# A change to a kernel

A Trainium2 kernel in Tile for eight cores. Each change is traced through the code before it is run; then its result is given, and at the end why.

## The inputs

From the reference program:

~~~python
D_MODEL = 1024
BATCH = 1
SEQ = 1024
DEPTH = 1
CHUNK = 64
D_MIX = D_MODEL
D_A = D_MIX // 2
H_A = 4
C_A = D_A // H_A
MIX_BLOCK = 128
D_B = D_MIX - D_A
HEAD_DIM = 64
H_B = D_B // HEAD_DIM
KV_B = 2
GQA = H_B // KV_B
WINDOW = 128
WIN_CHUNKS = WINDOW // CHUNK
N_BUCKETS = 32
MAX_DISTANCE = 128
IN_WIDTH = 2 * D_A + D_B + 2 * KV_B * HEAD_DIM
D_FF = -(-8 * D_MODEL // (3 * 256)) * 256
EPS = 1e-6
NEG = -1e30
kernel_name = "hybrid_sgu_swa_sink_t5_trunk"
_drawn_inputs = setup_float32
def setup_float32(seed: int = 0) -> dict:
    key = jax.random.key(0)
    ks = jax.random.split(key, 18)
    f32 = jnp.float32
    nrm = lambda k, shape, s: jax.random.normal(k, shape, f32) * s
    return {
        "x": nrm(ks[0], (BATCH, SEQ, D_MODEL), 1.0),
        "mix_norm_g": 1.0 + nrm(ks[1], (DEPTH, D_MODEL), 0.05),
        "w_in": nrm(ks[2], (DEPTH, D_MODEL, IN_WIDTH), D_MODEL ** -0.5),
        "sgu_ln_g": 1.0 + nrm(ks[3], (DEPTH, D_A), 0.05),
        "sgu_ln_b": nrm(ks[4], (DEPTH, D_A), 0.02),
        "sgu_w": nrm(ks[5], (DEPTH, H_A, MIX_BLOCK, MIX_BLOCK), MIX_BLOCK ** -0.5),
        "sgu_b": 1.0 + nrm(ks[6], (DEPTH, H_A, MIX_BLOCK), 0.1),
        "sinks": nrm(ks[7], (DEPTH, H_B), 0.5),
        "rel_bias": nrm(ks[8], (N_BUCKETS, H_B), 0.5),
        "group_norm_g": 1.0 + nrm(ks[9], (DEPTH, D_MIX), 0.05),
        "w_out": nrm(ks[10], (DEPTH, D_MIX, D_MODEL), D_MIX ** -0.5),
        "ffn_norm_g": 1.0 + nrm(ks[11], (DEPTH, D_MODEL), 0.05),
        "w_gate": nrm(ks[12], (DEPTH, D_MODEL, D_FF), D_MODEL ** -0.5),
        "w_up": nrm(ks[13], (DEPTH, D_MODEL, D_FF), D_MODEL ** -0.5),
        "w_down": nrm(ks[14], (DEPTH, D_FF, D_MODEL), D_FF ** -0.5),
        "final_norm_g": 1.0 + nrm(ks[15], (D_MODEL,), 0.05),
    }
def setup_float32(seed=0):
    import zlib
    import numpy as np
    out = dict(_drawn_inputs(seed))
    spreads = {}
    factors = {'sgu_ln_g': 11.454, 'sgu_ln_b': 27.865, 'sinks': 46.696, 'sgu_b': 3.105}
    for name, (base, spread) in spreads.items():
        noise = np.random.default_rng([zlib.crc32(name.encode()), seed]).standard_normal(out[name].shape)
        drawn = base * np.exp(spread * noise) if base else spread * noise
        out[name] = __import__('jax').numpy.asarray(drawn.astype(out[name].dtype))
    for name, factor in factors.items():
        out[name] = (out[name] * factor).astype(out[name].dtype)
    return out
def setup_inputs():
    return {k: jnp.asarray(v).astype(jnp.bfloat16) for k, v in setup_float32(0).items()}
~~~

## The kernel

This version passes the check below.

~~~python
import math
import ml_dtypes
import numpy as np
from concourse import bass, mybir
from concourse.libnrt import PhysicalAddress, get_dma_mask_from_physical, logical_to_physical_core_id
BF = mybir.dt.bfloat16
F32 = mybir.dt.float32
POOL = mybir.EngineType.Pool
ACTF = mybir.ActivationFunctionType
ALU = mybir.AluOpType
AX = mybir.AxisListType
EPS = 1e-6
NF = 11
def input_shard_spec():
    return {
        "w_gate": (None, None, "hbm"),
        "w_up": (None, None, "hbm"),
        "w_down": (None, None, "hbm"),
        "final_norm_g": ("hbm",),
    }
def core_of(arm, rank):
    log = arm.logical - arm.logical % 8 + rank
    pa = PhysicalAddress.from_phys(logical_to_physical_core_id(log, arm.node_id_4), arm.node_id_4)
    return pa, get_dma_mask_from_physical(arm.pa.phys, pa.phys)
def bucket(rel):
    n = abs(rel)
    if n < 8:
        v = n
    else:
        v = 8 + int(np.float32(np.log(np.float32(n) / np.float32(8))) / np.float32(math.log(16)) * np.float32(8))
        v = min(v, 15)
    return v + (16 if rel > 0 else 0)
def tables():
    bf = ml_dtypes.bfloat16
    tab = np.zeros((128, 448), np.float32)
    tab[:, 0:128] = np.eye(128)
    for q in range(128):
        tab[63 - q % 64, 128 + q] = 1.0
    tab[64, 128:192] = 1.0
    for s in range(191):
        tab[bucket(s - 127), 256 + s] = 8.0
    mask = np.zeros((8, 8, 128), np.float32)
    mask[0, :, :64] = -1e30
    blocks = np.zeros((4, 512), np.float32)
    for h in range(4):
        blocks[h, h * 128:(h + 1) * 128] = 1.0
    return {k: np.ascontiguousarray(v.astype(bf)) for k, v in
            dict(const=tab, mask=mask.reshape(8, 1024), blocks=blocks).items()}
def kernel(tc, ins, outs):
    nc = tc.nc
    out = outs[0]
    groups = [list(range(8))]
    tab = {k: nc.inline_tensor(v, name="tab_" + k) for k, v in tables().items()}
    pid = nc.partition_id()
    h = nc.snap(pid % 2)
    prev = (pid + 7) % 8
    with (
        tc.sbuf_pool(name="sb", bufs=1) as sb,
        tc.psum_pool(name="acc", bufs=6) as pacc,
        tc.psum_pool(name="ptr", bufs=2) as ptr,
        tc.tile_pool(name="dr", bufs=1, space=bass.MemoryType.DRAM) as dr,
    ):
        def S(name, shape, dt=BF, tag=None):
            return sb.tile(shape, dt, name=name, tag=tag or name)
        def acc(name, shape=(128, 512), dt=F32):
            return pacc.tile(list(shape), dt, name=name, tag="acc")
        def trp(name, shape):
            return ptr.tile(list(shape), BF, name=name, tag="tr")
        eps_t = S("eps_t", [128, 1], F32)
        nc.vector.memset(eps_t[:], EPS)
        x = ins["x"][0]
        win = ins["w_in"][0].rearrange("(k p) c -> p k c", p=128)
        const = S("const", [128, 448])
        nc.sync.dma_start(out=const[:], in_=tab["const"][:, :])
        ident = const[:, 0:128]
        flip = const[0:65, 128:256]
        onehot = const[0:32, 256:448]
        rb = S("rb", [32, 8])
        nc.gpsimd.dma_start(out=rb[:], in_=ins["rel_bias"][:, :])
        xo = S("xo", [128, 1024])
        nc.sync.dma_start(out=xo[:], in_=x[bass.ds(pid * 128, 128), :])
        xh = S("xh", [64, 1024])
        nc.sync.dma_start(out=xh[:], in_=x[bass.ds(prev * 128 + 64, 64), :])
        vec = S("vec", [24, 128])
        nc.gpsimd.dma_start(out=vec[0:8, :], in_=ins["mix_norm_g"][0].rearrange("(a b) -> a b", b=128))
        nc.gpsimd.dma_start(out=vec[8:16, :], in_=ins["group_norm_g"][0].rearrange("(a b) -> a b", b=128))
        nc.gpsimd.dma_start(out=vec[16:24, :], in_=ins["ffn_norm_g"][0].rearrange("(a b) -> a b", b=128))
        wkv = S("wkv", [128, 8, 256])
        nc.sync.dma_start(out=wkv[:], in_=win[:, :, 1536:1792])
        wq = S("wq", [128, 8, 512])
        nc.sync.dma_start(out=wq[:, 0:4, :], in_=win[:, 0:4, 1024:1536])
        biasu = S("biasu", [65, 8, 128])
        tsb = S("tsb", [8, 192])
        td = dr.tile([8, 192], BF, name="td")
        wva = S("wva", [128, 8, 512])
        wz = S("wz", [128, 512])
        nc.vector.memset(wz[:], 0.0)
        warm = S("warm", [128, 1], F32)
        nc.scalar.activation(warm[:], eps_t[:], ACTF.Sqrt)
        def spin(n, name):
            t = acc(name)
            for _ in range(n):
                nc.tensor.matmul(t[:], wz[:, 0:128], wz[:], start=True, stop=True)
        spin(4, "spin0")
        tps = acc("tps", [8, 192])
        nc.tensor.matmul(tps[:], rb[:], onehot, start=True, stop=True)
        nc.vector.tensor_copy(tsb[:], tps[:])
        nc.sync.dma_start(out=td[:], in_=tsb[:])
        nc.sync.dma_start(out=wq[:, 4:8, :], in_=win[:, 4:8, 1024:1536])
        nc.sync.dma_start(out=wva[:, 0:4, :], in_=win[:, 0:4, 512:1024])
        tda = td[:]
        nc.sync.dma_start(out=biasu[0:64, :, :], in_=bass.AP(tda.tensor, tda.offset, [[1, 64], [192, 8], [1, 128]]))
        nc.sync.dma_start(out=biasu[64:65, :, :].rearrange("p a b -> p (a b)"), in_=tab["mask"][bass.ds(pid, 1), :])
        sink = S("sink", [128, 8])
        nc.sync.dma_start(out=sink[:], in_=ins["sinks"][0:1, :].to_broadcast([128, 8]))
        nc.sync.dma_start(out=wva[:, 4:8, :], in_=win[:, 4:8, 512:1024])
        sw = S("sw", [128, 4, 128])
        nc.gpsimd.dma_start(out=sw[:], in_=ins["sgu_w"][0].rearrange("h p q -> p h q"))
        sbt = S("sbt", [4, 128])
        nc.gpsimd.dma_start(out=sbt[:], in_=ins["sgu_b"][0])
        blocks = S("blocks", [4, 512])
        nc.gpsimd.dma_start(out=blocks[:], in_=tab["blocks"][:, :])
        wu = S("wu", [128, 8, 512])
        nc.sync.dma_start(out=wu[:, 0:4, :], in_=win[:, 0:4, 0:512])
        nc.sync.dma_start(out=wu[:, 4:8, :], in_=win[:, 4:8, 0:512])
        lng = S("lng", [128, 512])
        nc.sync.dma_start(out=lng[:], in_=ins["sgu_ln_g"][0:1, :].to_broadcast([128, 512]))
        lnb = S("lnb", [128, 512])
        nc.sync.dma_start(out=lnb[:], in_=ins["sgu_ln_b"][0:1, :].to_broadcast([128, 512]))
        wo = S("wo", [128, 8, 1024])
        wov = ins["w_out"][0].rearrange("(k p) c -> p k c", p=128)
        nc.sync.dma_start(out=wo[:, 4:8, :], in_=wov[:, 4:8, :])
        nc.sync.dma_start(out=wo[:, 0:4, 0:512], in_=wov[:, 0:4, 0:512])
        nc.sync.dma_start(out=wo[:, 0:4, 512:1024], in_=wov[:, 0:4, 512:1024])
        wgv = ins["w_gate"][0].rearrange("(k p) c -> p k c", p=128)
        wupv = ins["w_up"][0].rearrange("(k p) c -> p k c", p=128)
        chunks = [(0, 2), (2, 4), (4, 6), (6, 8), (8, 11)]
        wg, wup = [], []
        for i, (a, b) in enumerate(chunks):
            if i < 4:
                tg = S(f"wg{i}", [128, 8, (b - a) * 128])
                tu = S(f"wup{i}", [128, 8, (b - a) * 128])
            else:
                tg = S(f"wg{i}", [128, 8, 512], tag="wq")[:, :, 0:(b - a) * 128]
                tu = S(f"wup{i}", [128, 8, 512], tag="wva")[:, :, 0:(b - a) * 128]
            wg.append(tg)
            wup.append(tu)
        def load_chunk(i):
            a, b = chunks[i]
            nc.sync.dma_start(out=wg[i][:] if i < 4 else wg[i], in_=wgv[:, :, a * 128:b * 128])
            nc.sync.dma_start(out=wup[i][:] if i < 4 else wup[i], in_=wupv[:, :, a * 128:b * 128])
        load_chunk(0)
        wdn = [S(f"wdn{i}", [128, NF, 512]) for i in range(2)]
        gfin = S("gfin", [128, 512])
        gfin2 = S("gfin2", [128, 256])
        def load_rest():
            for i in range(1, len(chunks)):
                load_chunk(i)
            for i in range(2):
                row = h * 1408 if i == 0 else (1 - h) * 1408
                src = ins["w_down"][0][bass.ds(row, 1408), :].rearrange("(j p) c -> p j c", p=128)
                nc.sync.dma_start(out=wdn[i][:, 0:6, :], in_=src[:, 0:6, :])
                nc.sync.dma_start(out=wdn[i][:, 6:11, :], in_=src[:, 6:11, :])
            fg = ins["final_norm_g"][:].unsqueeze(0)
            nc.sync.dma_start(out=gfin[:], in_=fg.to_broadcast([128, 512]))
            for c in range(2):
                nc.sync.dma_start(out=gfin2[c * 64:(c + 1) * 64, :],
                                  in_=fg[:, c * 256:(c + 1) * 256].to_broadcast([64, 256]))
        gat0 = S("gat0", [128, 4, 2, 512])
        gat1 = S("gat1", [128, 2, 4, 2, 256])
        gst = S("gst", [128, 3, 4, 2], F32)
        h2T = S("h2T", [128, 2, 8, 128])
        res = S("res", [128, 2, 512])
        rbc = S("rbc", [128, 2, 128], F32)
        ones = S("ones", [128, 128], F32)
        nc.gpsimd.memset(ones[:], 1.0)
        gT = S("gT", [128, NF, 256])
        gP = S("gP", [128, NF, 256])
        nc.vector.memset(gat0[:].rearrange("p a b c -> p (a b c)").bitcast(F32), 1.0)
        nc.gpsimd.memset(gat1[:].rearrange("p q a b c -> p (q a b c)").bitcast(F32), 1.0)
        nc.vector.memset(gst[:], 1.0)
        fold = S("fold", [128, 128], F32)
        for c in range(2):
            nc.vector.tensor_tensor(fold[:, c * 64:(c + 1) * 64], ident[:, 0:64], ident[:, 64:128], ALU.add)
        mhalf = S("mhalf", [128, 4], F32)
        nc.vector.memset(mhalf[:], -0.5)
        scr = S("scr", [128, 1024])
        def rsqrt(name, src, width=1, scale=None, parts=128):
            t = S(name + "_e", [parts, width], F32)
            nc.vector.tensor_scalar(t[:], src, scale, EPS, ALU.mult, ALU.add)
            r = S(name + "_r", [parts, width], F32)
            nc.gpsimd.tensor_tensor(r[:], t[:], mhalf[0:parts, 0:width], ALU.pow)
            return r
        def x_norm(name, src, parts):
            ss = S(name + "_ss", [parts, 1], F32)
            nc.scalar.activation(scr[0:parts, :], src, ACTF.Square, accum_out=ss[:])
            rt = S(name + "_rt", [parts, 1], F32)
            nc.scalar.activation(rt[:], ss[:], ACTF.Sqrt, bias=eps_t[0:parts, :], scale=1.0 / 1024)
            r = S(name + "_r", [parts, 1], F32)
            nc.vector.reciprocal(r[:], rt[:])
            xn = S(name + "_n", [parts, 1024])
            nc.vector.tensor_scalar(xn[:], src, r[:], None, ALU.mult)
            return xn
        with (
            tc.collective(
                replica_groups=groups,
                shared_outs=[gat0[:], gat1[:], gst[:], h2T[:], rbc[:], res[:], gP[:]],
                sems=8,
            ) as cc,
            tc.manual_schedule(engines={mybir.EngineType.PE, mybir.EngineType.Activation, mybir.EngineType.DVE}),
        ):
            sem_h, sem_r, sem_g0, sem_g1, sem_g2, sem_o0, sem_o1, sem_o2 = cc.sems
            vps = trp("vps", [128, 24])
            nc.tensor.transpose(vps[:], vec[:], ident[0:24, 0:24])
            cols = S("cols", [128, 24])
            nc.vector.tensor_copy(cols[:], vps[:])
            def gcols(a, n, w):
                return cols[:, a:a + n].unsqueeze(2).to_broadcast([128, n, w])
            xon = x_norm("xo", xo[:], 128)
            xhn = x_norm("xh", xh[:], 64)
            nc.scalar.activation(warm[:], eps_t[:], ACTF.Exp)
            spin(4, "spin1")
            hT = S("hT", [128, 8, 192])
            for n in range(2):
                tp = trp(f"xoT{n}", [128, 4, 128])
                for k in range(4):
                    nc.tensor.transpose(tp[:, k, :], xon[:, (n * 4 + k) * 128:(n * 4 + k + 1) * 128], ident)
                nc.vector.tensor_tensor(hT[:, n * 4:n * 4 + 4, 64:192], tp[:], gcols(n * 4, 4, 128), ALU.mult)
            tph = trp("xhT", [128, 8, 64])
            for k in range(8):
                nc.tensor.transpose(tph[:, k, :], xhn[:, k * 128:(k + 1) * 128], ident[0:64, 0:64])
            nc.vector.tensor_tensor(hT[:, :, 0:64], tph[:], gcols(0, 8, 64), ALU.mult)
            vw = S("vw", [128, 2, 2, 65])
            nc.gpsimd.memset(vw[:], 1.0)
            def v_proj(c):
                vp = acc(f"vp{c}", [128, 128])
                for k in range(8):
                    nc.tensor.matmul(vp[:], hT[:, k, c * 64:c * 64 + 128], wkv[:, k, 128:256],
                                     start=(k == 0), stop=(k == 7))
                nc.scalar.copy(vw[:, c, :, 0:64], vp[:].rearrange("p (g d) -> p g d", g=2))
            v_proj(1)
            kps = acc("kps", [128, 192])
            for k in range(8):
                nc.tensor.matmul(kps[:], wkv[:, k, 0:128], hT[:, k, :], start=(k == 0), stop=(k == 7))
            kT = S("kT", [128, 2, 192])
            nc.vector.tensor_copy(kT[:, 0, :], kps[:])
            ksw = acc("ksw", [128, 192])
            for c in range(2):
                nc.tensor.matmul(ksw[c * 64:(c + 1) * 64, :], ident[:, (1 - c) * 64:(2 - c) * 64], kT[:, 0, :],
                                 start=True, stop=True, skip_group_check=True)
            nc.vector.tensor_copy(kT[:, 1, :], ksw[:])
            qT = S("qT", [128, 4, 128])
            for n in range(2):
                qps = acc(f"qps{n}", [128, 2, 128])
                for t in range(2):
                    for k in range(8):
                        c0 = (n * 2 + t) * 128
                        nc.tensor.matmul(qps[:, t, :], wq[:, k, c0:c0 + 128], hT[:, k, 64:192],
                                         start=(k == 0), stop=(k == 7))
                nc.vector.tensor_copy(qT[:, n * 2:n * 2 + 2, :], qps[:])
            L = [acc(f"L{r}", [128, 4, 128]) for r in range(2)]
            bview = biasu[:].rearrange("p (t r) c -> p r t c", r=2)
            sview = sink[:].rearrange("p (t r) -> p r t", r=2)
            for r in range(2):
                nc.tensor.matmul(L[r][:], flip, bview[:, r], start=True, stop=False, skip_group_check=True)
            for r in range(2):
                ps = slice(r * 64, (r + 1) * 64)
                for t in range(4):
                    for c in range(2):
                        nc.tensor.matmul(
                            L[r][c * 64:(c + 1) * 64, t, :], qT[ps, t, c * 64:(c + 1) * 64],
                            kT[ps, (t // 2) ^ r, c * 64:c * 64 + 128],
                            start=False, stop=(t == 3), skip_group_check=True)
            v_proj(0)
            mx = S("mx", [128, 2, 4], F32)
            m = S("m", [128, 2, 4], F32)
            nm = S("nm", [128, 2, 4], F32)
            sm = S("sm", [128, 2, 4], F32)
            p = S("p", [128, 8, 128])
            es = S("es", [128, 2, 4], F32)
            for r in range(2):
                nc.vector.reduce_max(mx[:, r, :], L[r][:], axis=AX.X)
                nc.vector.scalar_tensor_tensor(m[:, r, :], mx[:, r, :], 0.125, sview[:, r, :], ALU.mult, ALU.max)
                nc.vector.tensor_scalar(nm[:, r, :], m[:, r, :], -1.0, None, ALU.mult)
                for t in range(4):
                    hd = r * 4 + t
                    nc.scalar.activation(p[:, hd, :], L[r][:, t, :], ACTF.Exp,
                                         bias=nm[:, r, t:t + 1], scale=0.125)
            nc.vector.tensor_tensor(sm[:], sview, m[:], ALU.subtract)
            nc.scalar.activation(es[:], sm[:], ACTF.Exp)
            vaps = acc("vaps")
            for k in range(8):
                nc.tensor.matmul(vaps[:], hT[:, k, 64:192], wva[:, k, :], start=(k == 0), stop=(k == 7))
            vg = S("vg", [128, 512], F32)
            nc.scalar.activation(vg[:], vaps[:], ACTF.Gelu_apprx_tanh)
            pT = S("pT", [128, 8, 128])
            for r in range(2):
                ptp = trp(f"ptp{r}", [128, 4, 128])
                for t in range(4):
                    nc.tensor.transpose(ptp[:, t, :], p[:, r * 4 + t, :], ident)
                nc.vector.tensor_copy(pT[:, r * 4:(r + 1) * 4, :], ptp[:])
            den = S("den", [128, 8], F32)
            rden = S("rden", [128, 8], F32)
            yb = S("yb", [128, 512])
            for g in range(2):
                hs = slice(g * 4, g * 4 + 4)
                yps = acc(f"yps{g}", [128, 4, 65])
                for i in range(4):
                    hd = g * 4 + i
                    for c in range(2):
                        nc.tensor.matmul(yps[c * 64:(c + 1) * 64, i, :],
                                         pT[:, (hd % 2) * 4 + hd // 2, c * 64:(c + 1) * 64],
                                         vw[:, c, g, :], start=True, stop=True, skip_group_check=True)
                nc.vector.tensor_tensor(den[:, hs].rearrange("p (t r) -> p t r", r=2),
                                        yps[:, :, 64].rearrange("p (t r) -> p t r", r=2),
                                        es[:].rearrange("p r t -> p t r")[:, g * 2:g * 2 + 2], ALU.add)
                nc.vector.reciprocal(rden[:, hs], den[:, hs])
                nc.vector.tensor_tensor(yb[:, g * 256:(g + 1) * 256].rearrange("p (h c) -> p h c", c=64),
                                        yps[:, :, 0:64], rden[:, hs].unsqueeze(2).to_broadcast([128, 4, 64]), ALU.mult)
            st = S("st", [128, 6], F32)
            nc.vector.bn_stats(st[:], vg[:])
            mv = S("mv", [128, 2], F32)
            nc.vector.bn_aggr(mv[:], st[:])
            rln = rsqrt("ln", mv[:, 1:2], scale=1.0)
            yT = S("yT", [128, 8, 128])
            def transpose_group(base, name, src):
                t = trp(name, [128, 4, 128])
                for k in range(4):
                    nc.tensor.transpose(t[:, k, :], src[:, k * 128:(k + 1) * 128], ident)
                nc.vector.tensor_tensor(yT[:, base:base + 4, :], t[:], gcols(8 + base, 4, 128), ALU.mult)
            def group_rstd(name, src):
                ss = S(name + "_ss", [128, 1], F32)
                nc.scalar.activation(scr[:, 0:512], src, ACTF.Square, accum_out=ss[:])
                return rsqrt(name, ss[:], scale=1.0 / 512)
            swT = S("swT", [128, 4, 128])
            swp = trp("swp", [128, 4, 128])
            for k in range(4):
                nc.tensor.transpose(swp[:, k, :], sw[:, k, :], ident)
            nc.vector.tensor_copy(swT[:], swp[:])
            nc.vector.memset(swT[64:128, :, 0:64], 0.0)
            vn = S("vn", [128, 512], F32)
            nc.vector.scalar_tensor_tensor(vn[:], vg[:], mv[:, 0:1], lng[:], ALU.subtract, ALU.mult)
            vn3 = S("vn3", [128, 512])
            nc.vector.scalar_tensor_tensor(vn3[:], vn[:], rln[:], lnb[:], ALU.mult, ALU.add)
            ups = acc("ups")
            for k in range(8):
                nc.tensor.matmul(ups[:], hT[:, k, 64:192], wu[:, k, :], start=(k == 0), stop=(k == 7))
            ug = S("ug", [128, 512], F32)
            nc.scalar.activation(ug[:], ups[:], ACTF.Gelu_apprx_tanh)
            mixp = acc("mixp")
            nc.tensor.matmul(mixp[:], sbt[:], blocks[:], start=True, stop=False, skip_group_check=True)
            for k in range(4):
                nc.tensor.matmul(mixp[:, k * 128:(k + 1) * 128], swT[:, k, :], vn3[:, k * 128:(k + 1) * 128],
                                 start=False, stop=(k == 3), skip_group_check=True)
            transpose_group(4, "ybT", yb)
            rb_ = group_rstd("gb", yb[:])
            ya = S("ya", [128, 512])
            nc.vector.tensor_tensor(ya[:], mixp[:], ug[:], ALU.mult)
            transpose_group(0, "yaT", ya)
            ra_ = group_rstd("ga", ya[:])
            tmid = S("tmid", [128, 1024], F32)
            x1b = S("x1b", [128, 1024])
            ss2 = S("ss2", [128, 2], F32)
            opb = [acc(f"opb{n}") for n in range(2)]
            for n in range(2):
                sl = slice(n * 512, (n + 1) * 512)
                for k in range(4, 8):
                    nc.tensor.matmul(opb[n][:], yT[:, k, :], wo[:, k, sl], start=(k == 4), stop=(k == 7))
                nc.vector.scalar_tensor_tensor(tmid[:, sl], opb[n][:], rb_[:], xo[:, sl], ALU.mult, ALU.add)
            opa = [acc(f"opa{n}") for n in range(2)]
            for n in range(2):
                sl = slice(n * 512, (n + 1) * 512)
                for k in range(4):
                    nc.tensor.matmul(opa[n][:], yT[:, k, :], wo[:, k, sl], start=(k == 0), stop=(k == 3))
                nc.vector.scalar_tensor_tensor(x1b[:, sl], opa[n][:], ra_[:], tmid[:, sl], ALU.mult, ALU.add)
                nc.scalar.activation(scr[:, sl], x1b[:, sl], ACTF.Square, accum_out=ss2[:, n:n + 1])
                t = trp(f"h2T{n}", [128, 4, 128])
                for k in range(4):
                    c0 = (n * 4 + k) * 128
                    nc.tensor.transpose(t[:, k, :], x1b[:, c0:c0 + 128], ident)
                nc.vector.tensor_tensor(h2T[:, 0, n * 4:(n + 1) * 4, :], t[:], gcols(16 + n * 4, 4, 128), ALU.mult)
                if n == 0:
                    for t in wg[1:] + wup[1:] + wdn:
                        nc.vector.memset(t[0:1, 0, 0:1], 0.0)
                    load_rest()
            def to_partner(msgs, sem):
                for arm in tc.SwitchCoreId([POOL], n=128):
                    s = arm.logical % 2
                    pa, mask = core_of(arm, (arm.logical % 8) ^ 1)
                    for dst, src, buf in msgs(s):
                        cc.remote_dma(dst, src, remote_sem=sem, pid=pa.pnc, routing_id=pa.rid, dma_engine_mask=mask)
                    cc.wait_inc(sem, len(msgs(s)) * mask.bit_count(), acquire=[m[2] for m in msgs(s)])
            to_partner(lambda s: [(h2T[:, 1], h2T[:, 0], h2T[:, 1])], sem_h)
            s2 = S("s2", [128, 1], F32)
            nc.vector.tensor_tensor(s2[:], ss2[:, 0:1], ss2[:, 1:2], ALU.add)
            r2 = rsqrt("f", s2[:], scale=1.0 / 1024)
            diag = S("diag", [128, 128], F32)
            nc.vector.tensor_scalar(diag[:], ident, r2[:], None, ALU.mult)
            def own_scale():
                rps = acc("rps", [128, 128])
                nc.tensor.matmul(rps[:], ones[:], diag[:], start=True, stop=True)
                nc.vector.tensor_copy(rbc[:, 0, :], rps[:])
                nc.vector.tensor_copy(res[:, bass.ds(h, 1), :].squeeze(1), x1b[:, bass.ds(h * 512, 512)])
                to_partner(lambda s: [(rbc[:, 1], rbc[:, 0], rbc[:, 1]),
                                      (res[:, s], x1b[:, (1 - s) * 512:(2 - s) * 512], res[:, 1 - s])], sem_r)
            sends = {3: (0, 4, sem_g0), 7: (4, 8, sem_g1), 10: (8, 11, sem_g2)}
            where = {f: (i, (f - a) * 128) for i, (a, b) in enumerate(chunks) for f in range(a, b)}
            gss = [S(f"gs{i}", [128, 256], F32) for i in range(3)]
            uss = [S(f"us{i}", [128, 256]) for i in range(3)]
            sgs = [S(f"sg{i}", [128, 256]) for i in range(3)]
            gus = {}
            def gate_up(f, part):
                i, c0 = where[f]
                if f not in gus:
                    gus[f] = acc(f"gu{f}", [128, 2, 2, 128])
                for j, w in enumerate((wg[i], wup[i])):
                    for k in range(8):
                        if part is None:
                            o, rhs = gus[f][:, j], h2T[:, :, k, :]
                        else:
                            o, rhs = gus[f][:, j, part, :], h2T[:, part, k, :]
                        nc.tensor.matmul(o, w[:, k, c0:c0 + 128], rhs, start=(k == 0), stop=(k == 7),
                                         skip_group_check=True)
            def activate(f):
                gu, gs, us, sg = gus[f], gss[f % 3], uss[f % 3], sgs[f % 3]
                rb2 = rbc[:].rearrange("p a b -> p (a b)")
                nc.vector.tensor_tensor(gs[:], gu[:, 0].rearrange("p a b -> p (a b)"), rb2, ALU.mult)
                nc.scalar.activation(sg[:], gs[:], ACTF.Silu)
                nc.vector.tensor_tensor(us[:], gu[:, 1].rearrange("p a b -> p (a b)"), rb2, ALU.mult)
                nc.vector.tensor_tensor(gT[:, f, bass.ds(h * 128, 128)], sg[:, 0:128], us[:, 0:128], ALU.mult)
                nc.vector.tensor_tensor(gT[:, f, bass.ds((1 - h) * 128, 128)], sg[:, 128:256], us[:, 128:256], ALU.mult)
            gate_up(0, 0)
            own_scale()
            gate_up(1, 0)
            gate_up(0, 1)
            activate(0)
            gate_up(1, 1)
            activate(1)
            for f in range(2, NF):
                gate_up(f, None)
                activate(f)
                if f in sends:
                    fa, fb, sem = sends[f]
                    for arm in tc.SwitchCoreId([POOL], n=128):
                        pa, mask = core_of(arm, (arm.logical % 8) ^ 1)
                        cc.remote_dma(gP[:, fa:fb, :], gT[:, fa:fb, :], remote_sem=sem, pid=pa.pnc,
                                      routing_id=pa.rid, dma_engine_mask=mask)
                        cc.wait_inc(sem, mask.bit_count(), acquire=[gP[:, fa:fb, :]])
            nc.scalar.activation(warm[:], eps_t[:], ACTF.Sqrt)
            def to_root(dst, src, sem):
                for arm in tc.SwitchCoreId([POOL], n=128):
                    r = arm.logical % 8
                    if r:
                        pa, mask = core_of(arm, 0)
                        cc.remote_dma(dst(r // 2, r % 2), src, remote_sem=sem,
                                      pid=pa.pnc, routing_id=pa.rid, dma_engine_mask=mask)
            def gathered(sem, msgs, bufs):
                for arm in tc.SwitchCoreId([POOL], n=128):
                    if arm.logical % 8 == 0:
                        n = 0
                        for q in range(1, 8):
                            src = core_of(arm, q)[0]
                            n += get_dma_mask_from_physical(src.phys, arm.pa.phys).bit_count()
                        cc.wait_inc(sem, n * msgs, acquire=bufs)
            def final_rstd(name, tot):
                rt = S(name + "_rt", [128, 4], F32)
                nc.scalar.activation(rt[:], tot, ACTF.Sqrt, bias=eps_t[:], scale=1.0 / 1024)
                rf = S(name + "_rf", [128, 4], F32)
                nc.vector.reciprocal(rf[:], rt[:])
                return rf
            ss3 = S("ss3", [128, 2], F32)
            for hf in range(2):
                cs = slice(hf * 256, (hf + 1) * 256)
                dps = acc(f"dps0{hf}", [128, 256])
                nc.tensor.matmul(dps[:], ident, res[:, 0, cs], start=True, stop=False)
                for i, g in enumerate((gT, gP)):
                    for j in range(NF):
                        nc.tensor.matmul(dps[:], g[:, j, 0:128], wdn[i][:, j, cs],
                                         start=False, stop=(i == 1 and j == NF - 1))
                nc.vector.tensor_tensor(gat0[:, 0, 0, cs], dps[:], gfin[:, cs], ALU.mult)
                to_root(lambda a, b: gat0[:, a, b, cs], gat0[:, 0, 0, cs], sem_o0)
                nc.scalar.activation(scr[:, 0:256], dps[:], ACTF.Square, accum_out=ss3[:, hf:hf + 1])
            nc.vector.tensor_tensor(gst[:, 0, 0, 0:1], ss3[:, 0:1], ss3[:, 1:2], ALU.add)
            to_root(lambda a, b: gst[:, 0, a, b:b + 1], gst[:, 0, 0, 0:1], sem_o0)
            gathered(sem_o0, 3, [gat0[:], gst[:, 0]])
            def finish0():
                outt = S("outt", [128, 4, 1024], tag="wo0")
                tot = S("tot0", [128, 4], F32)
                nc.vector.tensor_tensor(tot[:], gst[:, 0, :, 0], gst[:, 0, :, 1], ALU.add)
                rf = final_rstd("f0", tot[:])
                for a in range(4):
                    src = gat0[:, a].rearrange("p b c -> p (b c)")
                    if a == 1:
                        nc.scalar.activation(outt[:, a, :], src, ACTF.Copy, scale=rf[:, a:a + 1])
                    else:
                        nc.vector.tensor_scalar(outt[:, a, :], src, rf[:, a:a + 1], None, ALU.mult)
                with tc.If(pid == 0):
                    for a in (0, 2, 1, 3):
                        nc.sync.dma_start(out=out[0, a * 256:a * 256 + 128, :], in_=outt[:, a, :])
            def finish1(q):
                outq = S(f"outq{q}", [128, 4, 2, 256], tag=f"outq{q}")
                fps = acc(f"fps{q}", [128, 8])
                nc.tensor.matmul(fps[:], fold[:], gst[:, 1 + q].rearrange("p a b -> p (a b)"), start=True, stop=True)
                tot = S(f"tot1{q}", [128, 4], F32)
                nc.vector.reduce_sum(tot[:], fps[:].rearrange("p (a b) -> p a b", b=2), axis=AX.X)
                rf = final_rstd(f"f1{q}", tot[:])
                for a in range(4):
                    src = gat1[:, q, a]
                    if a == 3:
                        nc.scalar.activation(outq[:, a], src, ACTF.Copy, scale=rf[:, a:a + 1])
                    else:
                        nc.vector.tensor_scalar(outq[:, a], src, rf[:, a:a + 1], None, ALU.mult)
                rows = out[0].rearrange("(a s q r) (b e c) -> s q e r a b c", s=2, q=2, r=64, b=2, e=2)
                with tc.If(pid == 0):
                    for b in range(2):
                        nc.sync.dma_start(out=rows[1, q, 0, :, :, b], in_=outq[0:64, :, b])
                        nc.scalar.dma_start(out=rows[1, q, 1, :, :, b], in_=outq[64:128, :, b])
            for q in range(2):
                dps = acc(f"dps1{q}", [128, 256])
                for e in range(2):
                    nc.tensor.matmul(dps[e * 64:(e + 1) * 64, :], ident[:, q * 64:(q + 1) * 64],
                                     res[:, 1, e * 256:(e + 1) * 256], start=True, stop=False, skip_group_check=True)
                for i, g in enumerate((gT, gP)):
                    for j in range(NF):
                        for e in range(2):
                            nc.tensor.matmul(dps[e * 64:(e + 1) * 64, :], g[:, j, 128 + q * 64:192 + q * 64],
                                             wdn[i][:, j, e * 256:(e + 1) * 256],
                                             start=False, stop=(i == 1 and j == NF - 1), skip_group_check=True)
                if q == 0:
                    finish0()
                sem = (sem_o1, sem_o2)[q]
                nc.vector.tensor_tensor(gat1[:, q, 0, 0, :], dps[:], gfin2[:], ALU.mult)
                to_root(lambda a, b: gat1[:, q, a, b, :], gat1[:, q, 0, 0, :], sem)
                nc.scalar.activation(scr[:, 0:256], dps[:], ACTF.Square, accum_out=gst[:, 1 + q, 0, 0:1])
                to_root(lambda a, b: gst[:, 1 + q, a, b:b + 1], gst[:, 1 + q, 0, 0:1], sem)
                gathered(sem, 2, [gat1[:, q], gst[:, 1 + q]])
                if q == 1:
                    finish1(0)
                    finish1(1)
~~~

## The check

Each version is built for the chip and then run in the instruction-level simulator with its race detector on. The run must end, and the outputs must be finite and agree with the reference within bounds. A version can fail by a data race, a semaphore race, a deadlock, NaN or inf, wrong values, a read of memory that it has not written, or a refusal by the build. The simulator fills memory that was never written with NaN and refuses most reads of bytes that still belong to an earlier tile. Tile gives a tile its slot at its first write; tiles of one tag take their slots in the order in which the code first writes them, while other ready work may be reordered; a deadlock over slots is found when the kernel is built.

## Change 1, to the kernel above

~~~diff
--- before.py
+++ after.py
@@ -70,6 +70,10 @@
         nc.vector.memset(eps_t[:], EPS)
         x = ins["x"][0]
         win = ins["w_in"][0].rearrange("(k p) c -> p k c", p=128)
+        vec = S("vec", [24, 128])
+        nc.scalar.dma_start(out=vec[0:8, :], in_=ins["mix_norm_g"][0].rearrange("(a b) -> a b", b=128))
+        nc.scalar.dma_start(out=vec[8:16, :], in_=ins["group_norm_g"][0].rearrange("(a b) -> a b", b=128))
+        nc.scalar.dma_start(out=vec[16:24, :], in_=ins["ffn_norm_g"][0].rearrange("(a b) -> a b", b=128))
         const = S("const", [128, 448])
         nc.sync.dma_start(out=const[:], in_=tab["const"][:, :])
         ident = const[:, 0:128]
@@ -77,22 +81,31 @@
         onehot = const[0:32, 256:448]
         rb = S("rb", [32, 8])
         nc.gpsimd.dma_start(out=rb[:], in_=ins["rel_bias"][:, :])
+        sw = S("sw", [128, 4, 128])
+        nc.gpsimd.dma_start(out=sw[:], in_=ins["sgu_w"][0].rearrange("h p q -> p h q"))
+        wkv = S("wkv", [128, 8, 256])
+        nc.sync.dma_start(out=wkv[:, 0:4, :], in_=win[:, 0:4, 1536:1792])
         xo = S("xo", [128, 1024])
         nc.sync.dma_start(out=xo[:], in_=x[bass.ds(pid * 128, 128), :])
         xh = S("xh", [64, 1024])
         nc.sync.dma_start(out=xh[:], in_=x[bass.ds(prev * 128 + 64, 64), :])
-        vec = S("vec", [24, 128])
-        nc.gpsimd.dma_start(out=vec[0:8, :], in_=ins["mix_norm_g"][0].rearrange("(a b) -> a b", b=128))
-        nc.gpsimd.dma_start(out=vec[8:16, :], in_=ins["group_norm_g"][0].rearrange("(a b) -> a b", b=128))
-        nc.gpsimd.dma_start(out=vec[16:24, :], in_=ins["ffn_norm_g"][0].rearrange("(a b) -> a b", b=128))
-        wkv = S("wkv", [128, 8, 256])
-        nc.sync.dma_start(out=wkv[:], in_=win[:, :, 1536:1792])
+        nc.sync.dma_start(out=wkv[:, 4:8, :], in_=win[:, 4:8, 1536:1792])
         wq = S("wq", [128, 8, 512])
         nc.sync.dma_start(out=wq[:, 0:4, :], in_=win[:, 0:4, 1024:1536])
+        nc.sync.dma_start(out=wq[:, 4:8, :], in_=win[:, 4:8, 1024:1536])
         biasu = S("biasu", [65, 8, 128])
         tsb = S("tsb", [8, 192])
         td = dr.tile([8, 192], BF, name="td")
         wva = S("wva", [128, 8, 512])
+        sbt = S("sbt", [4, 128])
+        nc.gpsimd.dma_start(out=sbt[:], in_=ins["sgu_b"][0])
+        blocks = S("blocks", [4, 512])
+        nc.gpsimd.dma_start(out=blocks[:], in_=tab["blocks"][:, :])
+        lnr = S("lnr", [1, 2, 512])
+        nc.gpsimd.dma_start(out=lnr[:, 0, :], in_=ins["sgu_ln_g"][0:1, :])
+        nc.gpsimd.dma_start(out=lnr[:, 1, :], in_=ins["sgu_ln_b"][0:1, :])
+        wone = S("wone", [1, 128])
+        nc.vector.memset(wone[:], 1.0)
         wz = S("wz", [128, 512])
         nc.vector.memset(wz[:], 0.0)
         warm = S("warm", [128, 1], F32)
@@ -105,28 +118,17 @@
         tps = acc("tps", [8, 192])
         nc.tensor.matmul(tps[:], rb[:], onehot, start=True, stop=True)
         nc.vector.tensor_copy(tsb[:], tps[:])
-        nc.sync.dma_start(out=td[:], in_=tsb[:])
-        nc.sync.dma_start(out=wq[:, 4:8, :], in_=win[:, 4:8, 1024:1536])
-        nc.sync.dma_start(out=wva[:, 0:4, :], in_=win[:, 0:4, 512:1024])
+        nc.scalar.dma_start(out=td[:], in_=tsb[:])
         tda = td[:]
         nc.sync.dma_start(out=biasu[0:64, :, :], in_=bass.AP(tda.tensor, tda.offset, [[1, 64], [192, 8], [1, 128]]))
         nc.sync.dma_start(out=biasu[64:65, :, :].rearrange("p a b -> p (a b)"), in_=tab["mask"][bass.ds(pid, 1), :])
         sink = S("sink", [128, 8])
         nc.sync.dma_start(out=sink[:], in_=ins["sinks"][0:1, :].to_broadcast([128, 8]))
+        nc.sync.dma_start(out=wva[:, 0:4, :], in_=win[:, 0:4, 512:1024])
         nc.sync.dma_start(out=wva[:, 4:8, :], in_=win[:, 4:8, 512:1024])
-        sw = S("sw", [128, 4, 128])
-        nc.gpsimd.dma_start(out=sw[:], in_=ins["sgu_w"][0].rearrange("h p q -> p h q"))
-        sbt = S("sbt", [4, 128])
-        nc.gpsimd.dma_start(out=sbt[:], in_=ins["sgu_b"][0])
-        blocks = S("blocks", [4, 512])
-        nc.gpsimd.dma_start(out=blocks[:], in_=tab["blocks"][:, :])
         wu = S("wu", [128, 8, 512])
         nc.sync.dma_start(out=wu[:, 0:4, :], in_=win[:, 0:4, 0:512])
         nc.sync.dma_start(out=wu[:, 4:8, :], in_=win[:, 4:8, 0:512])
-        lng = S("lng", [128, 512])
-        nc.sync.dma_start(out=lng[:], in_=ins["sgu_ln_g"][0:1, :].to_broadcast([128, 512]))
-        lnb = S("lnb", [128, 512])
-        nc.sync.dma_start(out=lnb[:], in_=ins["sgu_ln_b"][0:1, :].to_broadcast([128, 512]))
         wo = S("wo", [128, 8, 1024])
         wov = ins["w_out"][0].rearrange("(k p) c -> p k c", p=128)
         nc.sync.dma_start(out=wo[:, 4:8, :], in_=wov[:, 4:8, :])
@@ -150,11 +152,12 @@
             nc.sync.dma_start(out=wg[i][:] if i < 4 else wg[i], in_=wgv[:, :, a * 128:b * 128])
             nc.sync.dma_start(out=wup[i][:] if i < 4 else wup[i], in_=wupv[:, :, a * 128:b * 128])
         load_chunk(0)
+        load_chunk(1)
         wdn = [S(f"wdn{i}", [128, NF, 512]) for i in range(2)]
         gfin = S("gfin", [128, 512])
         gfin2 = S("gfin2", [128, 256])
         def load_rest():
-            for i in range(1, len(chunks)):
+            for i in range(2, len(chunks)):
                 load_chunk(i)
             for i in range(2):
                 row = h * 1408 if i == 0 else (1 - h) * 1408
@@ -176,7 +179,7 @@
         nc.gpsimd.memset(ones[:], 1.0)
         gT = S("gT", [128, NF, 256])
         gP = S("gP", [128, NF, 256])
-        nc.vector.memset(gat0[:].rearrange("p a b c -> p (a b c)").bitcast(F32), 1.0)
+        nc.gpsimd.memset(gat0[:].rearrange("p a b c -> p (a b c)").bitcast(F32), 1.0)
         nc.gpsimd.memset(gat1[:].rearrange("p q a b c -> p (q a b c)").bitcast(F32), 1.0)
         nc.vector.memset(gst[:], 1.0)
         fold = S("fold", [128, 128], F32)
@@ -210,16 +213,28 @@
             tc.manual_schedule(engines={mybir.EngineType.PE, mybir.EngineType.Activation, mybir.EngineType.DVE}),
         ):
             sem_h, sem_r, sem_g0, sem_g1, sem_g2, sem_o0, sem_o1, sem_o2 = cc.sems
+            swT = S("swT", [128, 4, 128])
+            swp = trp("swp", [128, 4, 128])
+            for k in range(4):
+                nc.tensor.transpose(swp[:, k, :], sw[:, k, :], ident)
+            nc.vector.tensor_copy(swT[:], swp[:])
+            nc.vector.memset(swT[64:128, :, 0:64], 0.0)
+            lnps = [acc(f"lnps{i}") for i in range(2)]
+            lngb = S("lngb", [128, 2, 512])
+            for i in range(2):
+                nc.tensor.matmul(lnps[i][:], wone[:], lnr[:, i, :], start=True, stop=True)
             vps = trp("vps", [128, 24])
             nc.tensor.transpose(vps[:], vec[:], ident[0:24, 0:24])
             cols = S("cols", [128, 24])
-            nc.vector.tensor_copy(cols[:], vps[:])
             def gcols(a, n, w):
                 return cols[:, a:a + n].unsqueeze(2).to_broadcast([128, n, w])
             xon = x_norm("xo", xo[:], 128)
             xhn = x_norm("xh", xh[:], 64)
             nc.scalar.activation(warm[:], eps_t[:], ACTF.Exp)
-            spin(4, "spin1")
+            for i in range(2):
+                nc.scalar.copy(lngb[:, i, :], lnps[i][:])
+            nc.vector.tensor_copy(cols[:], vps[:])
+            spin(1, "spin1")
             hT = S("hT", [128, 8, 192])
             for n in range(2):
                 tp = trp(f"xoT{n}", [128, 4, 128])
@@ -317,11 +332,6 @@
                 nc.vector.reciprocal(rden[:, hs], den[:, hs])
                 nc.vector.tensor_tensor(yb[:, g * 256:(g + 1) * 256].rearrange("p (h c) -> p h c", c=64),
                                         yps[:, :, 0:64], rden[:, hs].unsqueeze(2).to_broadcast([128, 4, 64]), ALU.mult)
-            st = S("st", [128, 6], F32)
-            nc.vector.bn_stats(st[:], vg[:])
-            mv = S("mv", [128, 2], F32)
-            nc.vector.bn_aggr(mv[:], st[:])
-            rln = rsqrt("ln", mv[:, 1:2], scale=1.0)
             yT = S("yT", [128, 8, 128])
             def transpose_group(base, name, src):
                 t = trp(name, [128, 4, 128])
@@ -332,28 +342,32 @@
                 ss = S(name + "_ss", [128, 1], F32)
                 nc.scalar.activation(scr[:, 0:512], src, ACTF.Square, accum_out=ss[:])
                 return rsqrt(name, ss[:], scale=1.0 / 512)
-            swT = S("swT", [128, 4, 128])
-            swp = trp("swp", [128, 4, 128])
-            for k in range(4):
-                nc.tensor.transpose(swp[:, k, :], sw[:, k, :], ident)
-            nc.vector.tensor_copy(swT[:], swp[:])
-            nc.vector.memset(swT[64:128, :, 0:64], 0.0)
+            transpose_group(4, "ybT", yb)
+            st = S("st", [128, 6], F32)
+            nc.vector.bn_stats(st[:], vg[:])
+            mv = S("mv", [128, 2], F32)
+            nc.vector.bn_aggr(mv[:], st[:])
+            rln = rsqrt("ln", mv[:, 1:2], scale=1.0)
             vn = S("vn", [128, 512], F32)
-            nc.vector.scalar_tensor_tensor(vn[:], vg[:], mv[:, 0:1], lng[:], ALU.subtract, ALU.mult)
+            nc.vector.scalar_tensor_tensor(vn[:], vg[:], mv[:, 0:1], lngb[:, 0, :], ALU.subtract, ALU.mult)
             vn3 = S("vn3", [128, 512])
-            nc.vector.scalar_tensor_tensor(vn3[:], vn[:], rln[:], lnb[:], ALU.mult, ALU.add)
+            nc.vector.scalar_tensor_tensor(vn3[:], vn[:], rln[:], lngb[:, 1, :], ALU.mult, ALU.add)
             ups = acc("ups")
             for k in range(8):
                 nc.tensor.matmul(ups[:], hT[:, k, 64:192], wu[:, k, :], start=(k == 0), stop=(k == 7))
             ug = S("ug", [128, 512], F32)
             nc.scalar.activation(ug[:], ups[:], ACTF.Gelu_apprx_tanh)
+            rb_ = group_rstd("gb", yb[:])
+            opb = [acc(f"opb{n}") for n in range(2)]
+            for n in range(2):
+                sl = slice(n * 512, (n + 1) * 512)
+                for k in range(4, 8):
+                    nc.tensor.matmul(opb[n][:], yT[:, k, :], wo[:, k, sl], start=(k == 4), stop=(k == 7))
             mixp = acc("mixp")
             nc.tensor.matmul(mixp[:], sbt[:], blocks[:], start=True, stop=False, skip_group_check=True)
             for k in range(4):
                 nc.tensor.matmul(mixp[:, k * 128:(k + 1) * 128], swT[:, k, :], vn3[:, k * 128:(k + 1) * 128],
                                  start=False, stop=(k == 3), skip_group_check=True)
-            transpose_group(4, "ybT", yb)
-            rb_ = group_rstd("gb", yb[:])
             ya = S("ya", [128, 512])
             nc.vector.tensor_tensor(ya[:], mixp[:], ug[:], ALU.mult)
             transpose_group(0, "yaT", ya)
@@ -361,17 +375,14 @@
             tmid = S("tmid", [128, 1024], F32)
             x1b = S("x1b", [128, 1024])
             ss2 = S("ss2", [128, 2], F32)
-            opb = [acc(f"opb{n}") for n in range(2)]
-            for n in range(2):
-                sl = slice(n * 512, (n + 1) * 512)
-                for k in range(4, 8):
-                    nc.tensor.matmul(opb[n][:], yT[:, k, :], wo[:, k, sl], start=(k == 4), stop=(k == 7))
-                nc.vector.scalar_tensor_tensor(tmid[:, sl], opb[n][:], rb_[:], xo[:, sl], ALU.mult, ALU.add)
             opa = [acc(f"opa{n}") for n in range(2)]
             for n in range(2):
                 sl = slice(n * 512, (n + 1) * 512)
+                nc.vector.scalar_tensor_tensor(tmid[:, sl], opb[n][:], rb_[:], xo[:, sl], ALU.mult, ALU.add)
                 for k in range(4):
                     nc.tensor.matmul(opa[n][:], yT[:, k, :], wo[:, k, sl], start=(k == 0), stop=(k == 3))
+            for n in range(2):
+                sl = slice(n * 512, (n + 1) * 512)
                 nc.vector.scalar_tensor_tensor(x1b[:, sl], opa[n][:], ra_[:], tmid[:, sl], ALU.mult, ALU.add)
                 nc.scalar.activation(scr[:, sl], x1b[:, sl], ACTF.Square, accum_out=ss2[:, n:n + 1])
                 t = trp(f"h2T{n}", [128, 4, 128])
@@ -379,10 +390,9 @@
                     c0 = (n * 4 + k) * 128
                     nc.tensor.transpose(t[:, k, :], x1b[:, c0:c0 + 128], ident)
                 nc.vector.tensor_tensor(h2T[:, 0, n * 4:(n + 1) * 4, :], t[:], gcols(16 + n * 4, 4, 128), ALU.mult)
-                if n == 0:
-                    for t in wg[1:] + wup[1:] + wdn:
-                        nc.vector.memset(t[0:1, 0, 0:1], 0.0)
-                    load_rest()
+            for t in wg[2:] + wup[2:] + wdn:
+                nc.vector.memset(t[0:1, 0, 0:1], 0.0)
+            load_rest()
             def to_partner(msgs, sem):
                 for arm in tc.SwitchCoreId([POOL], n=128):
                     s = arm.logical % 2
~~~

### Trace

1. Diff in order:
- `vec`: three loads move from gpsimd to scalar, ahead of `const`.
- `sw`: load moves up. `wkv`: load split into 0:4 and 4:8. `wq` 4:8: moves up.
- `sbt`, `blocks`: move up. New `lnr` [1,2,512] by two gpsimd DMAs; new `wone` [1,128] by memset.
- `td`: store moves to scalar. `wva` 0:4: moves after `sink`. `lng`, `lnb` removed.
- `load_chunk(1)` issued early; `load_rest` starts at 2.
- `gat0` memset: vector to gpsimd.
- `swT`/`swp` move to the start of the manual section. New `lnps0/1` (tag acc) and `lngb` [128,2,512]. `cols` copy follows both x_norms; `spin1` drops to one matmul.
- `transpose_group(4)` precedes bn_stats; `vn`, `vn3` read `lngb`.
- `rb_` and the `opb` matmuls precede `mixp`; `tmid` moves into the opa loop; x1b and h2T get a second loop.
- Touch-memsets and `load_rest()` follow that loop, on `wg[2:]`, `wup[2:]`, `wdn`.

2. Early loads. `vec[0:8]`, `[8:16]`, `[16:24]` cover all 24 partitions before `transpose(vps, vec)`. `wkv` 0:4 plus 4:8 covers 8, as do both halves of `wq` and `wva`. These are plain same-dtype copies, which the Trainium skill's DMA page allows from the SP and ACT queues. Each remaining name is declared above its DMA.

3. Can the scalar store to `td` block ACT and Sync together? It needs `tsb`, from DVE's copy of `tps`, from PE with `rb` (Pool queue) and `onehot` (in `const`, sync, earlier). None of these needs a later ACT or Sync instruction. The `biasu` load reads `td` through `tda.tensor`, a tile of the dr pool whose write is the printed DMA, so Tile tracks a write followed by a read. The issuing queue changed, but completion is still awaited by the reader. No cycle.

4. Layernorm broadcast. `matmul(lnps[i], wone, lnr[:, i, :])`: stationary [1,128], moving [1,512], K=1, output [128,512] fp32, 2048 bytes, exactly one bank. Every output row is 1.0 times the bf16 gain or bias, a single product, so rounding back to bf16 in `nc.scalar.copy(lngb[:, i, :], ...)` is exact. `lnr` halves 0 and 1 are both loaded and `wone` is memset. ScalarE may read PSUM. `vn` reads `lngb[:, 0]` as gain and `vn3` reads `lngb[:, 1]` as bias: the same pairing as `lng`, `lnb`.

5. acc slots, six. First writes: spin0, tps, lnps0, lnps1, spin1, vp1, kps, ksw, qps0, qps1, each taking a free slot. Does qps0 wait on something that waits on qps0? It may need the lnps0 copy on ACT, if it gets that tile's slot. ACT's order is Square, Sqrt (xo), Square, Sqrt (xh), Exp, copy lnps0, copy lnps1, copy vp1. The copies precede any ACT instruction that depends on hT, and lnps matmuls are earlier on PE. Closed by `nc.scalar.copy(lngb[:, i, :], lnps[i][:])` standing before vp1's copy on ACT.

6. tr slots, two. Order: swp, vps, xoT0, xoT1, xhT, ptp0, ptp1, ybT, yaT, h2T0, h2T1. xoT0 needs swp free: the `swT` copy is the first DVE instruction of the section. xoT1 needs vps free: the `cols` copy. DVE order is swT copy, memset, xo reciprocal and scale, xh reciprocal and scale, cols copy, hT n=0. PE's xoT0 waits only on swp and xon; xoT1 waits on cols, which needs nothing from xoT0. xhT waits on the hT n=0 multiply, whose `cols` operand is now written. The moved cols copy precedes its first reader.

7. `swT[64:128, :, 0:64]` is zeroed after the copy, in the same order as before, and stays untouched until mixp. Its source `sw` is loaded earlier on gpsimd.

8. Middle section. PE: ptp, yps, ybT transposes, ups, opb0, opb1, mixp, yaT, opa0, opa1, h2T0, h2T1. DVE: yb, yT 4:8, bn_stats, bn_aggr, ln scale, vn, vn3, gb scale, ya, yT 0:4, ga scale, tmid0, tmid1, x1b0, h2T0, x1b1, h2T1. ACT: vg, ug, gb Square, ga Square, x1b Squares. The gb scale on DVE waits on ACT's Square behind `ug`, which needs ups; ups needs only hT and wu. mixp needs vn3, ahead of the gb scale on DVE. ya needs mixp and ug. No backward edge.

9. Slots there: ups, opb0, opb1, mixp, opa0, opa1 are six consecutive tiles. opa1 can begin while opb0 and opb1 are still held, since mixp and ups do not share its slot; the tile six before opa1 is yps1, long read. gu0 then reuses ups's slot, free after `ug`. tmid reads opb on DVE after rb_; opb is held, not overwritten. Each tile starts its own bank with start=True; mixp still starts with the whole-bank sbt matmul.

10. tmid0 and tmid1 are both written before x1b reads them; `sl` is redefined in the second loop. opa1 finishing before x1b0 changes only timing. `scr` and `ss2` keep ACT order.

11. Late weights. wg0, wg1, wup0, wup1 have their own tags and are DMA-written early. The memsets touch wg2..4, wup2..4, wdn0, wdn1; `load_rest` loads chunks 2, 3, 4 and both wdn. wg4 takes tag wq: its first write waits for the release of wq, last read by qps; wup4 waits for wva, last read by vaps. Both reads precede on PE. All 11 columns arrive.

12. gat0 memset on Pool. Bytes 4*2*512*2 = 8192 in SBUF, legal for GpSimd, finite bits. Could it land after a remote write? It is traced before the collective that lists `gat0[:]` in shared_outs, and Tile orders accesses to the tile; DVE's later write to gat0 waits on it likewise.

13. SBUF space. Growth: lnr 2048 + wone 256; lngb 2048 replaces lng and lnb, 2048. Per-partition totals: inputs through wu 39680; lngb, wo, wg/wup, wdn give 113408; gfin through gP 150368; fold through ug 177792; ya through outq 208000. Small tiles at 32-byte padding: about 1408. That is 209408, plus 2304 = 211712 against about 208 KiB (the Trainium skill's SBUF page gives about 208 KiB usable). It fits by about 1,100 bytes: tight, and a hidden allocation is not visible.

14. Weighing. No slot cycle, unwritten read or changed value was found. The riskiest new access is qps0's possible reuse of the lnps0 bank, closed by ACT's copy placed before vp1's copy. The remaining risk is the SBUF margin of about 1,100 bytes. A pass is forecast.

Verdict before the run: it passes the check (chance of passing: 86 in 100).

### Result

The version passed the check.

## Why change 1 passed

A near version failed with a data race:

~~~text
concourse.bass_interp.WorkerRaceCondition: Worker process crashed during simulation: 1 (exit code 1)
Worker 1 raised bass_rust.RaceCondition: Multi-core race on gat0_207: prior op issued by core 0, current op issued by core 5 (detected on core 0)
WRITE(gat0_207) without proper synchronization with prior op WRITE(gat0_207) which is core 0 DVE instruction #19, but this WRITE is only synchronized with core 0 DVE instructions through #4.
Prior Instruction I-291 : DVE Memset wait:S[DMAHOSTGEN0_88]>=16 out=[dt.float32@gat0_207_set:[[2048, 128], [1, 2048]]] mode=Const constant=1065353216  update:S[DVE_88]++1 layer=timed_kernel
[cut]
~~~

From that version to this one:

~~~diff
--- before.py
+++ after.py
@@ -180,4 +180,5 @@
         gT = S("gT", [128, NF, 256])
         gP = S("gP", [128, NF, 256])
+        nc.gpsimd.memset(gat0[:].rearrange("p a b c -> p (a b c)").bitcast(F32), 1.0)
         nc.gpsimd.memset(gat1[:].rearrange("p q a b c -> p (q a b c)").bitcast(F32), 1.0)
         nc.vector.memset(gst[:], 1.0)
@@ -245,5 +246,4 @@
                 nc.tensor.transpose(tph[:, k, :], xhn[:, k * 128:(k + 1) * 128], ident[0:64, 0:64])
             nc.vector.tensor_tensor(hT[:, :, 0:64], tph[:], gcols(0, 8, 64), ALU.mult)
-            nc.vector.memset(gat0[:].rearrange("p a b c -> p (a b c)").bitcast(F32), 1.0)
             vw = S("vw", [128, 2, 2, 65])
             nc.gpsimd.memset(vw[:], 1.0)
~~~

The easiest break is the `gat0` fill. Seven peers write core 0's `gat0` through `to_root`. Core 5, with `r` = 5, targets `gat0[:, 2, 1, cs]`.

Core 0 must finish filling the buffer before any peer write. The near version's message gives the rule: a remote write must be synchronized with the earlier local write. There core 0's memset is DVE instruction #19, while core 5's write is synchronized with that engine only through #4. The message names the pair.

The near diff's second hunk is that memset, traced after the `hT` multiplies, inside the collective. The passing version writes `nc.gpsimd.memset(gat0[:]...)` before `tc.collective(... shared_outs=[gat0[:], ...])`. Opening the collective after that fill likely lets peers learn that the buffer is ready; its internals are not printed.

No later exchange in the printed code orders core 5's write after core 0's fill. `core_of(arm, (arm.logical % 8) ^ 1)` pairs core 5 with core 4 and core 0 with core 1. `gathered` makes core 0's later accesses wait for arrivals; it does not hold a peer's send. The Trainium skill says that engines run in parallel and synchronize only through semaphores.

Changing DVE for Pool is not shown to matter by itself; the earlier passing kernel filled `gat0` on DVE before the collective.

On a chip. No chip run of this version is shown, and a pass in the simulator leaves that open.

The trace in hindsight. The forecast was right. Step 12 decided it: the fill "is traced before the collective that lists `gat0[:]` in shared_outs", which is what the near version lacked. Step 14 nevertheless ranked `qps0`'s bank reuse as riskiest.

One step is too narrow. Step 8 says "ups needs only hT and wu". `ups` also needs a free slot among the six of tag `acc`, so it waits for an earlier tile's readers; those come earlier, so the conclusion stands.

The recounts agree: 8192 bytes for `gat0`, matching 2048 float32 in the message, and 211712 bytes in step 13, about 1,100 under the limit. The result settles that open space doubt: the build accepted it. Step 12 left the collective's internal signalling unexamined, as it is not printed.

To carry over. When the initial fill of a buffer that peers write remotely is moved, check that it is still traced before the collective listing it in `shared_outs`, or that some signal from its core reaches every sender after it.
